# A change to a kernel

A Trainium2 kernel in Tile for eight cores. Each change is traced through the code before it is run; then its result is given, and at the end why.

## The inputs

From the reference program:

~~~python
D_MODEL = 2048
BATCH = 1
SEQ = 512
DEPTH = 1
HEAD_DIM = 64
A_HEADS = 8
A_WIDTH = A_HEADS * HEAD_DIM
DILATED_PAIRS = ((128, 1), (512, 4), (2048, 16))
B_WIDTH = 512
CONV_WIDTH = 31
C_Q_HEADS = 16
C_KV_HEADS = 2
C_WIDTH = C_Q_HEADS * HEAD_DIM
C_WINDOW = 128
MIX_WIDTH = A_WIDTH + B_WIDTH + C_WIDTH
IN_WIDTHS = (A_WIDTH, A_WIDTH, A_WIDTH,
             B_WIDTH, B_WIDTH,
             C_WIDTH, C_KV_HEADS * HEAD_DIM, C_KV_HEADS * HEAD_DIM)
IN_WIDTH = sum(IN_WIDTHS)
D_FF = -(-(8 * D_MODEL) // (3 * 256)) * 256
BLOCK = 128
EPS = 1e-6
kernel_name = "hybrid_dilated_conformer_swa_sink_block"
_drawn_inputs = setup_float32
def setup_float32(seed: int = 0) -> dict:
    key = jax.random.key(0)
    ks = jax.random.split(key, 17)
    f32 = jnp.float32
    nrm = lambda k, shp: jax.random.normal(k, shp, dtype=f32)
    return {
        "x": nrm(ks[0], (BATCH, SEQ, D_MODEL)),
        "norm1_g": 1.0 + 0.02 * nrm(ks[1], (DEPTH, D_MODEL)),
        "w_in": nrm(ks[2], (DEPTH, D_MODEL, IN_WIDTH)) * D_MODEL ** -0.5,
        "a_q_g": 1.0 + 0.02 * nrm(ks[3], (DEPTH, HEAD_DIM)),
        "a_k_g": 1.0 + 0.02 * nrm(ks[4], (DEPTH, HEAD_DIM)),
        "conv_w": nrm(ks[5], (DEPTH, CONV_WIDTH, B_WIDTH)) * CONV_WIDTH ** -0.5,
        "conv_b": 0.02 * nrm(ks[6], (DEPTH, B_WIDTH)),
        "conv_ln_g": 1.0 + 0.02 * nrm(ks[7], (DEPTH, B_WIDTH)),
        "conv_ln_b": 0.02 * nrm(ks[8], (DEPTH, B_WIDTH)),
        "c_q_g": 1.0 + 0.02 * nrm(ks[9], (DEPTH, HEAD_DIM)),
        "c_k_g": 1.0 + 0.02 * nrm(ks[10], (DEPTH, HEAD_DIM)),
        "c_sinks": 0.5 * nrm(ks[11], (DEPTH, C_Q_HEADS)),
        "w_out": nrm(ks[12], (DEPTH, MIX_WIDTH, D_MODEL)) * MIX_WIDTH ** -0.5,
        "norm2_g": 1.0 + 0.02 * nrm(ks[13], (DEPTH, D_MODEL)),
        "w_gate": nrm(ks[14], (DEPTH, D_MODEL, D_FF)) * D_MODEL ** -0.5,
        "w_up": nrm(ks[15], (DEPTH, D_MODEL, D_FF)) * D_MODEL ** -0.5,
        "w_down": nrm(ks[16], (DEPTH, D_FF, D_MODEL)) * D_FF ** -0.5,
    }
def setup_float32(seed=0):
    import zlib
    import numpy as np
    out = dict(_drawn_inputs(seed))
    spreads = {}
    factors = {'norm1_g': 6.191,
     'a_q_g': 8.0,
     'a_k_g': 8.0,
     'conv_b': 17.287,
     'conv_ln_g': 35.366,
     'conv_ln_b': 36.42,
     'c_q_g': 8.0,
     'c_k_g': 8.0,
     'c_sinks': 200.0,
     'norm2_g': 12.438}
    for name, (base, spread) in spreads.items():
        noise = np.random.default_rng([zlib.crc32(name.encode()), seed]).standard_normal(out[name].shape)
        drawn = base * np.exp(spread * noise) if base else spread * noise
        out[name] = __import__('jax').numpy.asarray(drawn.astype(out[name].dtype))
    for name, factor in factors.items():
        out[name] = (out[name] * factor).astype(out[name].dtype)
    return out
def setup_inputs():
    return {k: jnp.asarray(v).astype(jnp.bfloat16) for k, v in setup_float32(0).items()}
~~~

## The kernel

This version passes the check below.

~~~python
import contextlib
import numpy as np
import ml_dtypes
import concourse.bass as bass
from concourse import mybir
BF = mybir.dt.bfloat16
F32 = mybir.dt.float32
FR = mybir.dt.float32r
A = mybir.AluOpType
AF = mybir.ActivationFunctionType
AX = mybir.AxisListType
EPS = 1e-6
NEG = -1e30
GROUP = [list(range(8))]
ALL = ("core_a", "core_b", "hbm")
def input_shard_spec():
    return {
        "conv_w": (None, None, ALL),
        "conv_b": (None, ALL),
        "conv_ln_g": (None, ALL),
        "conv_ln_b": (None, ALL),
        "c_sinks": (None, ALL),
        "w_out": (None, None, ALL),
        "norm2_g": (None, ALL),
        "w_gate": (None, None, ALL),
        "w_up": (None, None, ALL),
        "w_down": (None, None, ALL),
    }
def _tables():
    i = np.arange(128)[:, None]
    j = np.arange(128)[None, :]
    ident = (i == j).astype(np.float32)
    ident2 = (i % 64 == np.arange(64)[None, :]).astype(np.float32)
    blk = (i // 64 == j // 64).astype(np.float32) / 64.0
    def mult(dist):
        m = ((dist >= 0) & (dist <= 128)).astype(np.float32)
        m += ((dist >= 0) & (dist % 4 == 0))
        m += ((dist >= 0) & (dist % 16 == 0))
        return m
    mC = [np.where((128 * d + i - j >= 0) & (128 * d + i - j <= 127), 0.0, NEG) for d in (1, 0)]
    ms = [mult(128 * d + i - j) for d in (3, 2, 1, 0)]
    ln = [np.where(m > 0, np.log(np.maximum(m, 1)), NEG).astype(np.float32) for m in ms]
    hi = [m.astype(ml_dtypes.bfloat16).astype(np.float32) for m in ln]
    lo = [np.where(m > 0, a - b, 0.0) for m, a, b in zip(ms, ln, hi)]
    t1 = np.concatenate([ident, ident2, blk], 1)
    t2 = np.concatenate(mC + hi + lo, 1)
    return t1.astype(ml_dtypes.bfloat16), t2.astype(ml_dtypes.bfloat16)
def kernel(tc, ins, outs):
    nc = tc.nc
    V, S, G, T = nc.vector, nc.scalar, nc.gpsimd, nc.tensor
    out = outs[0]
    t1np, t2np = _tables()
    t1d = nc.inline_tensor(t1np, name="tab1")
    t2d = nc.inline_tensor(t2np, name="tab2")
    dep_info = mybir.DependencyInfo(mybir.DependencyClass.Sync, mybir.DependencyReason.DATA)
    def after(a, b):
        tc.add_manual_dep(a.ins, b.ins.name, dep_info)
    cst = tc.sbuf_pool(name="cst", bufs=1)
    main = tc.sbuf_pool(name="main", bufs=1)
    wk = tc.sbuf_pool(name="wk", bufs=2)
    stack = contextlib.ExitStack()
    psp = tc.psum_pool(name="psp", bufs=8)
    order = tc.manual_schedule(engines={mybir.EngineType.Activation, mybir.EngineType.PE, mybir.EngineType.DVE})
    with cst as cp, main as mp, wk as wp, psp as pp, order:
        def bank():
            return pp.tile([128, 512], F32, name="bank", tag="bank")
        def bankb():
            return pp.tile([128, 1024], BF, name="bankb", tag="bank")
        t1 = cp.tile([128, 320], BF, name="t1")
        ident, ident2, blk = t1[:, 0:128], t1[:, 128:192], t1[:, 192:320]
        identr = cp.tile([128, 128], FR, name="identr")
        ones = cp.tile([128, 128], BF, name="ones")
        onesf = cp.tile([128, 128], F32, name="onesf")
        g1 = cp.tile([128, 16], F32, name="g1")
        vec = cp.tile([128, 8], F32, name="vec")
        ckg = cp.tile([128, 64], BF, name="ckg")
        sink = cp.tile([128, 2], BF, name="sink")
        qs = cp.tile([128, 2], F32, name="qs")
        skf = cp.tile([128, 2], F32, name="skf")
        nsk = cp.tile([128, 2], F32, name="nsk")
        wo = mp.tile([128, 2, 8, 256], BF, name="wo")
        wgu = mp.tile([128, 16, 1408], BF, name="wgu")
        xs = mp.tile([128, 4, 256], BF, name="xs")
        mixAB = [mp.tile([128, 256], BF, name=f"mixAB{h}") for h in range(2)]
        mixC = [mp.tile([128, 256], BF, name=f"mixC{h}") for h in range(2)]
        gAB = [mp.tile([128, 8, 256], BF, name=f"gAB{h}") for h in range(2)]
        gC = [mp.tile([128, 8, 256], BF, name=f"gC{h}") for h in range(2)]
        x1 = mp.tile([128, 2, 512], BF, name="x1")
        x1g = [mp.tile([128, 2, 256], BF, name=f"x1g{h}") for h in range(2)]
        gX = [mp.tile([128, 8, 512], BF, name=f"gX{h}") for h in range(2)]
        st1 = [mp.tile([1, 512], F32, name=f"st1{h}") for h in range(2)]
        gst1 = [mp.tile([8, 512], F32, name=f"gst1{h}") for h in range(2)]
        st2 = [mp.tile([1, 256], F32, name=f"st2{h}") for h in range(2)]
        gst2 = [mp.tile([8, 256], F32, name=f"gst2{h}") for h in range(2)]
        RB = [mp.tile([128, 256], F32, name=f"RB{h}") for h in range(2)]
        gA = [[mp.tile([128, 8, 256], BF, name=f"gA0{i}") for i in range(5)], []]
        gL = [mp.tile([128, 4, 256], BF, name="gL0"), None]
        cur = [None, 0]
        def bcast(dst, src, pattern="R p f -> S p R f", sizes=None):
            cc = cur[0]
            s = cc.sems[cur[1]]
            cur[1] += 1
            inc = cc.remote_dma_broadcast_einops(dst, src, remote_sem=s, repeat=pattern, sizes=sizes)
            cc.wait_inc(s, inc, acquire=[dst])
        def sigmoid(dst, src, tmp):
            V.tensor_scalar(tmp, src, -43.0, None, A.max)
            S.activation(tmp, tmp, AF.Exp, scale=-1.0)
            S.activation(tmp, tmp, AF.Ln, bias=1.0)
            S.activation(dst, tmp, AF.Exp, scale=-1.0)
        def fill(g, n):
            r = None
            for _ in range(n):
                r = next(g, None)
            return r
        def drain(g):
            r = None
            for v in g:
                r = v
            return r
        hooks = {}
        def gate_up(hf):
            gx = gX[hf][:].rearrange("p r (m c) -> p (r m) c", m=2)
            def finish(i, pg):
                pgv = pg[:].rearrange("p (t c) -> p t c", t=2)
                np_ = 128 if i < 5 else 64
                gu = wp.tile([128, 2, 256], BF, name="gu")
                if i < 5:
                    V.tensor_tensor(gu[:], pgv, RB[hf][:].unsqueeze(1).to_broadcast([128, 2, 256]), A.mult)
                else:
                    V.tensor_tensor(gu[0:64, 0, :], pg[0:64, 0:256], RB[hf][0:64, :], A.mult)
                    V.tensor_tensor(gu[0:64, 1, :], pg[64:128, 0:256], RB[hf][64:128, :], A.mult)
                sg = wp.tile([128, 256], F32, name="sg", tag="sg")
                sgv = sg[0:np_, :]
                sigmoid(sgv, gu[0:np_, 0, :], sgv)
                yield
                yield
                yield
                yield
                yield
                at = wp.tile([128, 256], BF, name="at")
                V.tensor_tensor(gu[0:np_, 0, :], gu[0:np_, 0, :], gu[0:np_, 1, :], A.mult)
                done = V.tensor_tensor(at[0:np_, :], gu[0:np_, 0, :], sgv, A.mult)
                if i < 5:
                    bcast(gA[hf][i][:], at[:])
                else:
                    bcast(gL[hf][:], at[0:64, :], "R (q a) f -> S (R q) a f", {"a": 4})
                for f in hooks.get((hf, i), ()):
                    after(f, done)
            fin = iter(())
            for i in range(6):
                pg = bank()
                n = 0
                for t in range(2 if i < 5 else 1):
                    c0 = t * 768 + i * 128 if i < 5 else 640
                    for k in range(16):
                        T.matmul(pg[:, t * 256:(t + 1) * 256], wgu[:, k, c0:c0 + 128], gx[:, k, :], start=k == 0, stop=k == 15)
                        n += 1
                        if n % 2 == 0:
                            next(fin, None)
                        yield
                drain(fin)
                fin = finish(i, pg)
            drain(fin)
            yield
        coll = tc.collective(
            replica_groups=GROUP,
            shared_outs=[t[:] for t in gAB + gC + gst1 + gX + gst2 + gA[0] + [gL[0]]],
            sems=18,
        )
        with tc.sbuf_pool(name="early", bufs=1) as ep, coll as cc:
            cur[:] = [cc, 0]
            hT = ep.tile([128, 16, 512], BF, name="hT")
            w = ep.tile([128, 16, 576], BF, name="w")
            t2 = ep.tile([128, 1280], BF, name="t2")
            mskC, mskH, mskL = t2[:, 0:256], t2[:, 256:768], t2[:, 768:1280]
            g1s = ep.tile([16, 128], BF, name="g1s")
            stg = ep.tile([32, 128], BF, name="stg")
            cw = ep.tile([32, 64], BF, name="cw")
            w2 = ep.tile([128, 16], F32, name="w2")
            Wd = ep.tile([128, 16, 64], BF, name="Wd")
            hp = ep.tile([128, 544], BF, name="hp")
            ss = ep.tile([128, 4], F32, name="ss")
            ssp = ep.tile([128, 4], F32, name="ssp")
            msx = ep.tile([128, 4], F32, name="msx")
            e2x = ep.tile([128, 4], F32, name="e2x")
            rs = ep.tile([128, 4], F32, name="rs")
            kss = ep.tile([128, 4], F32, name="kss")
            dgE = ep.tile([128, 4, 128], BF, name="dgE")
            qA = ep.tile([64, 512], FR, name="qA")
            kA = ep.tile([64, 512], FR, name="kA")
            qC = ep.tile([64, 2, 512], FR, name="qC")
            kC = ep.tile([64, 512], FR, name="kC")
            vA = ep.tile([128, 4, 64], BF, name="vA")
            vC = ep.tile([128, 4, 64], BF, name="vC")
            ckn = ep.tile([128, 4, 64], FR, name="ckn")
            xh = [t[:].rearrange("p (r k) c -> p r (k c)", r=2) for t in gX]
            def x(rb, c0, c1):
                return xh[rb // 2][:, rb % 2, c0:c1]
            S.dma_start(out=t1[:], in_=t1d[:, :])
            S.dma_start(out=g1s[:], in_=ins["norm1_g"][0].rearrange("(k p) -> k p", p=128))
            G.memset(stg[:], 0.0)
            G.memset(cw[:], 0.0)
            V.memset(ones[:], 1.0)
            V.memset(onesf[:], 1.0)
            V.memset(hp[:], 0.0)
            pid = nc.sync.partition_id()
            kv = nc.sync.snap(pid // 4)
            xv = ins["x"][0]
            xr = xv.rearrange("(r p) c -> p r c", p=128)
            wi = ins["w_in"][0].rearrange("(k p) c -> p k c", p=128)
            def load_w(c0, off, n, k0=0, k1=16):
                nc.sync.dma_start(out=w[:, k0:k1, c0:c0 + n], in_=wi[:, k0:k1, bass.ds(off, n)])
            def load_x(c0, c1):
                for h in range(2):
                    nc.sync.dma_start(out=xh[h][:, :, c0:c1], in_=xr[:, h * 2:h * 2 + 2, c0:c1])
            load_x(0, 512)
            load_x(512, 1024)
            load_w(0, 1536 + pid * 64, 64, 0, 8)
            load_w(64, 2048 + pid * 64, 64, 0, 8)
            load_x(1024, 1536)
            load_x(1536, 2048)
            load_w(0, 1536 + pid * 64, 64, 8, 16)
            load_w(64, 2048 + pid * 64, 64, 8, 16)
            G.dma_start(out=cw[0:31, :], in_=ins["conv_w"][0])
            G.dma_start(out=sink[:], in_=ins["c_sinks"][0:1, :].to_broadcast([128, 2]))
            G.dma_start(out=stg[0:2, :], in_=ins["norm2_g"][0].rearrange("(k p) -> k p", p=128))
            def small(q, row, c0, nm):
                q.dma_start(out=stg[row:row + 1, c0:c0 + 64], in_=ins[nm][0:1, :])
            small(G, 4, 0, "conv_b")
            small(G, 5, 0, "conv_ln_g")
            small(G, 6, 0, "conv_ln_b")
            load_w(128, 2560 + pid * 128, 128, 0, 8)
            load_w(128, 2560 + pid * 128, 128, 8, 16)
            small(nc.sync, 3, 0, "c_q_g")
            small(nc.sync, 3, 64, "c_q_g")
            small(nc.sync, 2, 0, "a_q_g")
            small(nc.sync, 2, 64, "a_k_g")
            nc.sync.dma_start(out=ckg[:], in_=ins["c_k_g"][0:1, :].to_broadcast([128, 64]))
            load_w(256, 1024 + pid * 64, 64)
            load_w(320, 3712 + kv * 64, 64)
            load_w(384, 3584 + kv * 64, 64)
            load_w(448, pid * 64, 64)
            load_w(512, 512 + pid * 64, 64)
            nc.sync.dma_start(out=t2[:], in_=t2d[:, :])
            wov = ins["w_out"][0]
            nc.sync.dma_start(out=wo[:, 1, :, :], in_=wov[1024:2048, :].rearrange("(r p) c -> p r c", p=128))
            nc.sync.dma_start(out=xs[:], in_=xr[:, :, bass.ds(pid * 256, 256)])
            nc.sync.dma_start(out=wo[0:64, 0, :, :], in_=wov[0:512, :].rearrange("(r p) c -> p r c", p=64))
            nc.sync.dma_start(out=wo[64:128, 0, :, :], in_=wov[512:1024, :].rearrange("(r p) c -> p r c", p=64))
            wgv = ins["w_gate"][0].rearrange("(k p) c -> p k c", p=128)
            wuv = ins["w_up"][0].rearrange("(k p) c -> p k c", p=128)
            gu2 = []
            for kc in range(2):
                k8 = slice(kc * 8, kc * 8 + 8)
                nc.sync.dma_start(out=wgu[:, k8, 0:256], in_=wgv[:, k8, 0:256])
                gu2.append(nc.sync.dma_start(out=wgu[:, k8, 768:1024], in_=wuv[:, k8, 0:256]))
            gu2 = []
            for kc in range(4):
                k4 = slice(kc * 4, kc * 4 + 4)
                gu2.append(nc.sync.dma_start(out=wgu[:, k4, 256:704], in_=wgv[:, k4, 256:704]))
                gu2.append(nc.sync.dma_start(out=wgu[:, k4, 1024:1408], in_=wuv[:, k4, 256:640]))
            gu2.append(nc.sync.dma_start(out=wgu[:, :, 704:768], in_=wuv[:, :, 640:704]))
            def paced(inst, n=1):
                for _ in range(n):
                    if gu2:
                        after(gu2.pop(0), inst)
            S.preload_act_table_set("natural_log_exp_and_others")
            pv = bankb()
            T.transpose(pv[:, 0:16], g1s[:, :], ident[0:16, 0:16])
            V.tensor_copy(g1[:], pv[:, 0:16])
            ug = bank()
            for c in range(4):
                for j in range(2):
                    pb = bankb()
                    for i in range(2):
                        k = c * 4 + j * 2 + i
                        for rb in range(4):
                            T.transpose(pb[:, i * 512 + rb * 128:i * 512 + (rb + 1) * 128], x(rb, k * 128, (k + 1) * 128), ident)
                    for i in range(2):
                        k = c * 4 + j * 2 + i
                        if i == 0:
                            V.tensor_scalar(hT[:, k, :], pb[:, 0:512], g1[:, k:k + 1], None, A.mult)
                        else:
                            S.activation(hT[:, k, :], pb[:, 512:1024], AF.Copy, scale=g1[:, k:k + 1])
                if c < 3:
                    V.scalar_tensor_tensor(x(3, c * 512, c * 512 + 512), x(3, c * 512, c * 512 + 512), 1.0, x(3, c * 512, c * 512 + 512), A.mult, A.mult,
                                           accum_out=ssp[:, c:c + 1])
                if c == 1:
                    for k in range(8):
                        T.matmul(ug[:], w[:, k, 0:128], hT[:, k, :], start=k == 0, stop=False)
            S.activation(x(0, 0, 2048), x(0, 0, 2048), AF.Square, accum_out=ss[:, 0:1])
            V.scalar_tensor_tensor(x(1, 0, 2048), x(1, 0, 2048), 1.0, x(1, 0, 2048), A.mult, A.mult, accum_out=ss[:, 1:2])
            def row_stats(h):
                c = slice(h * 2, h * 2 + 2)
                V.tensor_scalar(msx[:, c], ss[:, c], 1.0 / 2048, EPS, A.mult, A.add)
                S.activation(rs[:, c], msx[:, c], AF.Ln)
                S.activation(rs[:, c], rs[:, c], AF.Exp, scale=-0.5)
                V.tensor_scalar(e2x[:, c], msx[:, c], EPS, None, A.mult)
                V.tensor_tensor(dgE[:, c, :], ident.unsqueeze(1).to_broadcast([128, 2, 128]), e2x[:, c].unsqueeze(2).to_broadcast([128, 2, 128]), A.mult)
            row_stats(0)
            for k in range(8, 16):
                T.matmul(ug[:], w[:, k, 0:128], hT[:, k, :], start=False, stop=k == 15)
            def proj(c0, n0, n1):
                ps = bank()
                for k in range(16):
                    yield T.matmul(ps[:, 0:n1 - n0], w[:, k, c0:c0 + 128], hT[:, k, n0:n1], start=k == 0, stop=k == 15)
                yield ps
            def vck(h2):
                pr = bank()
                prv = pr[:, 0:384].rearrange("p (b c) -> p b c", b=2)
                for b in range(2):
                    rb = h2 * 2 + b
                    for k in range(16):
                        yield T.matmul(prv[:, b, :], hT[:, k, rb * 128:(rb + 1) * 128], w[:, k, 256:448], start=k == 0, stop=k == 15)
                yield prv
            def conv(h):
                yp = bank()
                for i in range(16):
                    yield T.matmul(yp[0:64, 0:256], Wd[:, i, :], hp[:, h * 256 + 2 * i:h * 256 + 2 * i + 256], start=i == 0, stop=i == 15)
                yield yp
            pc = proj(128, 0, 512)
            fill(pc, 8)
            tp_ = bankb()
            T.transpose(tp_[0:64, 32:64], cw[:, :], ident[0:32, 0:32])
            T.transpose(tp_[:, 0:32], stg[:, :], ident[0:32, 0:32])
            V.tensor_scalar(w2[0:64, :], tp_[0:64, 32:64:2], 1.0, None, A.mult)
            V.tensor_scalar(w2[64:128, :], tp_[0:64, 33:64:2], 1.0, None, A.mult)
            G.tensor_tensor(Wd[:], ident2.unsqueeze(1).to_broadcast([128, 16, 64]),
                            w2[:].unsqueeze(2).to_broadcast([128, 16, 64]), A.mult)
            V.tensor_copy(vec[:], tp_[:, 0:8])
            wb = {}
            def gate_a(h):
                c = slice(h * 256, h * 256 + 256)
                dgR = wa.tile([128, 2, 128], F32, name="dgR", tag="f1k", bufs=4)
                V.tensor_tensor(dgR[:], ident.unsqueeze(1).to_broadcast([128, 2, 128]), rs[:, h * 2:h * 2 + 2].unsqueeze(2).to_broadcast([128, 2, 128]), A.mult)
                rsb = bank()
                T.matmul(rsb[:, 0:256], onesf[:], dgR[:].rearrange("p a b -> p (a b)"), start=True, stop=True)
                RSB = wa.tile([128, 256], F32, name="RSB", tag="f1k", bufs=4)
                S.copy(RSB[:], rsb[:, 0:256])
                ugs = wa.tile([128, 256], F32, name="ugs", tag="f1k", bufs=4)
                V.tensor_tensor(ugs[:], ug[:, c], RSB[:], A.mult)
                th = wa.tile([64, 256], F32, name="th", tag="t64")
                sigmoid(th[:], ugs[64:128, :], th[:])
                wb[h] = ugs, th
            def gate_b(h):
                ugs, th = wb.pop(h)
                V.tensor_tensor(hp[0:64, 30 + h * 256:30 + h * 256 + 256], th[:], ugs[0:64, :], A.mult)
                a, b = (0, 286) if h == 0 else (285, 543)
                V.tensor_copy(hp[64:128, a:b], hp[0:64, a + 1:b + 1])
            wa = stack.enter_context(tc.sbuf_pool(name="wa", bufs=2, reuse_waits="tile"))
            gate_a(0)
            S.activation(x(2, 0, 2048), x(2, 0, 2048), AF.Square, accum_out=ss[:, 2:3])
            V.scalar_tensor_tensor(x(3, 1536, 2048), x(3, 1536, 2048), 1.0, x(3, 1536, 2048), A.mult, A.mult, accum_out=ssp[:, 3:4])
            V.tensor_reduce(ss[:, 3:4], ssp[:], AX.X, A.add)
            fill(pc, 8)
            psC = fill(pc, 1)
            V.tensor_scalar(qs[:], vec[:, 2:4], 0.125, None, A.mult)
            V.tensor_copy(identr[:], ident)
            V.tensor_copy(skf[:], sink[:])
            V.tensor_scalar(nsk[:], sink[:], -1.0, None, A.mult)
            gate_b(0)
            def sq_of(ps, c):
                sq = wa.tile([128, 256], BF, name="sq")
                S.activation(sq[:], ps[:, c], AF.Square)
                return sq
            def norm_stat(sq, h):
                mp_ = bank()
                T.matmul(mp_[:, 0:256], ones[:], dgE[:, h * 2:h * 2 + 2, :].rearrange("p a b -> p (a b)"), start=True, stop=False)
                T.matmul(mp_[:, 0:256], blk, sq[:], start=False, stop=True)
                r = wa.tile([128, 256], F32, name="qr", tag="f1k", bufs=4)
                S.activation(r[:], mp_[:, 0:256], AF.Ln)
                S.activation(r[:], r[:], AF.Exp, scale=-0.5)
                return r
            def qC_norm(h, r):
                c = slice(h * 256, h * 256 + 256)
                for e in range(2):
                    hs = slice(e * 64, e * 64 + 64)
                    V.scalar_tensor_tensor(qC[:, e, c], psC[hs, c], qs[hs, 1:2], r[hs, :], A.mult, A.mult)
            def qkA_norm(h, ps, r):
                c = slice(h * 256, h * 256 + 256)
                V.scalar_tensor_tensor(qA[:, c], ps[0:64, 0:256], qs[0:64, 0:1], r[0:64, :], A.mult, A.mult)
                V.scalar_tensor_tensor(kA[:, c], ps[64:128, 0:256], vec[64:128, 2:3], r[64:128, :], A.mult, A.mult)
            def ck_norm(h2, prv):
                for b in range(2):
                    rb = h2 * 2 + b
                    ks = wa.tile([128, 64], BF, name="ks")
                    S.activation(ks[:], prv[:, b, 128:192], AF.Square, accum_out=kss[:, rb:rb + 1])
                kh = kss[:, h2 * 2:h2 * 2 + 2]
                V.scalar_tensor_tensor(kh, kh, 1.0 / 64, e2x[:, h2 * 2:h2 * 2 + 2], A.mult, A.add)
                S.activation(kh, kh, AF.Ln)
                S.activation(kh, kh, AF.Exp, scale=-0.5)
                for b in range(2):
                    rb = h2 * 2 + b
                    V.scalar_tensor_tensor(ckn[:, rb, :], prv[:, b, 128:192], kss[:, rb:rb + 1], ckg[:], A.mult, A.mult)
            def ck_T(h2):
                kp = bank()
                for b in range(2):
                    T.matmul(kp[0:64, b * 128:(b + 1) * 128], ckn[:, h2 * 2 + b, :], identr[:], start=True, stop=True)
                S.copy(kC[:, h2 * 256:h2 * 256 + 256], kp[0:64, 0:256])
            def v_copy(h2, prv):
                for b in range(2):
                    rb = h2 * 2 + b
                    V.tensor_scalar(vC[:, rb, :], prv[:, b, 64:128], rs[:, rb:rb + 1], None, A.mult)
                    V.tensor_scalar(vA[:, rb, :], prv[:, b, 0:64], rs[:, rb:rb + 1], None, A.mult)
            ys = {}
            def conv_stat(h, yp):
                y = wa.tile([64, 256], BF, name="y")
                ysq = wa.tile([64, 256], BF, name="ysq", bufs=1)
                V.tensor_scalar(y[:], yp[0:64, 0:256], vec[0:64, 4:5], None, A.add)
                V.tensor_tensor(ysq[:], y[:], y[:], A.mult)
                ys[h] = y, ysq
            def conv_send(h):
                sp = bank()
                for j, t in enumerate(ys[h]):
                    T.matmul(sp[0:1, j * 256:(j + 1) * 256], ones[0:64, 0:1], t[:], start=True, stop=True)
                S.copy(st1[h][:], sp[0:1, :])
                bcast(gst1[h][:], st1[h][:], "R p f -> S (R p) f")
            ln = {}
            def ln_a(h):
                mu = bank()
                T.matmul(mu[0:64, :], onesf[0:8, 0:64], gst1[h][:], start=True, stop=True)
                mus = wa.tile([64, 256], F32, name="mus", tag="t64")
                var = wa.tile([64, 256], F32, name="var", tag="t64")
                V.tensor_scalar(mus[:], mu[0:64, 0:256], 1.0 / 512, None, A.mult)
                V.tensor_tensor(var[:], mus[:], mus[:], A.mult)
                V.scalar_tensor_tensor(var[:], mu[0:64, 256:512], 1.0 / 512, var[:], A.mult, A.subtract)
                V.tensor_scalar(var[:], var[:], 0.0, EPS, A.max, A.add)
                S.activation(var[:], var[:], AF.Ln)
                S.activation(var[:], var[:], AF.Exp, scale=-0.5)
                ln[h] = mus, var
            def ln_b(h):
                mus, var = ln[h]
                V.tensor_tensor(mus[:], ys[h][0][:], mus[:], A.subtract)
                V.tensor_tensor(mus[:], mus[:], var[:], A.mult)
                V.tensor_scalar(mus[:], mus[:], vec[0:64, 5:6], vec[0:64, 6:7], A.mult, A.add)
                sigmoid(var[:], mus[:], var[:])
            def ln_c(h):
                mus, var = ln[h]
                V.tensor_tensor(mixAB[h][64:128, :], mus[:], var[:], A.mult)
                bcast(gAB[h][64:128, :, :], mixAB[h][64:128, :])
            class Unit:
                def __init__(self, qb, dil):
                    self.qb, self.dil = qb, dil
                    self.H = 1 if dil else 2
                    self.k0 = 0 if dil else max(qb - 1, 0)
                    self.nk = (qb + 1 - self.k0) * 128
                def scores(self):
                    qb, nk, k0 = self.qb, self.nk, self.k0
                    self.sp = sp = bank()
                    if self.dil:
                        T.matmul(sp[:, 0:nk], ident, mskH[:, 512 - nk:512], start=True, stop=False)
                        T.matmul(sp[:, 0:nk], ident, mskL[:, 512 - nk:512], start=False, stop=False)
                        T.matmul(sp[:, 0:nk], qA[:, qb * 128:(qb + 1) * 128], kA[:, 0:nk], start=False, stop=True)
                        return
                    for h in range(2):
                        T.matmul(sp[:, h * nk:(h + 1) * nk], ident, mskC[:, 256 - nk:256], start=h == 0, stop=False, skip_group_check=True)
                    for h in range(2):
                        T.matmul(sp[:, h * nk:(h + 1) * nk], qC[:, h, qb * 128:(qb + 1) * 128], kC[:, k0 * 128:k0 * 128 + nk],
                                 start=False, stop=h == 1, skip_group_check=True)
                def exps(self):
                    H, nk, tag = self.H, self.nk, "CA"[self.dil]
                    spv = self.sp[:, 0:H * nk].rearrange("p (h c) -> p h c", h=H)
                    negM = wa.tile([128, H], F32, name="negM" + tag)
                    V.tensor_reduce(negM[:], spv, AX.X, A.max, negate=True)
                    if not self.dil:
                        V.tensor_tensor(negM[:], negM[:], nsk[:], A.min)
                        self.es = es = wa.tile([128, H], F32, name="es")
                        V.tensor_tensor(es[:], negM[:], skf[:], A.add)
                    self.P = wa.tile([128, H, 512 // H], BF, name="P" + tag, tag="P", bufs=3)
                    self.den = wa.tile([128, H], F32, name="den" + tag)
                    for h in range(H):
                        S.activation(self.P[:, h, 0:nk], spv[:, h, :], AF.Exp, bias=negM[:, h:h + 1], accum_out=self.den[:, h:h + 1])
                    if not self.dil:
                        S.activation(es[:], es[:], AF.Exp)
                def diag(self):
                    H, den = self.H, self.den
                    if not self.dil:
                        V.tensor_tensor(den[:], den[:], self.es[:], A.add)
                    V.reciprocal(den[:], den[:])
                    self.dg = wa.tile([128, H, 128], BF, name="dg" + "CA"[self.dil])
                    for h in range(H):
                        V.tensor_scalar(self.dg[:, h, :], ident, den[:, h:h + 1], None, A.mult)
                def turn(self):
                    H, nkb = self.H, self.nk // 128
                    tp = bank()
                    for kb in range(nkb):
                        for h in range(H):
                            o = (kb * H + h) * 128
                            T.matmul(tp[:, o:o + 128], self.P[:, h, kb * 128:(kb + 1) * 128], self.dg[:, h, :], start=True, stop=True)
                    self.pT = wa.tile([128, 512], BF, name="pT" + "CA"[self.dil], tag="pT", bufs=3)
                    n = nkb * H * 128
                    if self.dil:
                        paced(V.tensor_copy(self.pT[:, 0:n], tp[:, 0:n]))
                    else:
                        paced(S.copy(self.pT[:, 0:n], tp[:, 0:n]))
                def values(self, op):
                    n, H, nkb = self.H * 128, self.H, self.nk // 128
                    c = (self.qb % 2) * n
                    vv = vA if self.dil else vC
                    for kb in range(nkb):
                        T.matmul(op[0:64, c:c + n], vv[:, self.k0 + kb, :], self.pT[:, kb * n:kb * n + n], start=kb == 0, stop=kb == nkb - 1)
            def outC(hf, op):
                opv = op[0:64, :].rearrange("p (b h c) -> p h b c", b=2, h=2)
                for h in range(2):
                    V.tensor_copy(mixC[hf][h * 64:h * 64 + 64, :].rearrange("p (b c) -> p b c", b=2), opv[:, h])
                bcast(gC[hf][:], mixC[hf][:])
            def outA(hf, op):
                V.tensor_copy(mixAB[hf][0:64, :], op[0:64, 0:256])
                bcast(gAB[hf][0:64, :, :], mixAB[hf][0:64, :])
            po = {}
            def o_windowed(hf):
                p = po[hf] = bank()
                for m in range(2):
                    pm = p[:, m * 256:(m + 1) * 256]
                    for b in range(2):
                        T.matmul(pm[:, b * 128:(b + 1) * 128], xs[:, hf * 2 + b, m * 128:(m + 1) * 128], ident, start=m + b == 0, stop=False, skip_group_check=True)
                for m in range(2):
                    pm = p[:, m * 256:(m + 1) * 256]
                    for k in range(8):
                        yield T.matmul(pm, wo[:, 1, k, m * 128:(m + 1) * 128], gC[hf][:, k, :], start=False, stop=False, skip_group_check=True)
            def o_rest(hf):
                for m in range(2):
                    pm = po[hf][:, m * 256:(m + 1) * 256]
                    for k in range(8):
                        yield T.matmul(pm, wo[:, 0, k, m * 128:(m + 1) * 128], gAB[hf][:, k, :], start=False, stop=m == 1 and k == 7, skip_group_check=True)
            def x1_send(hf):
                pv_ = po[hf][:].rearrange("p (m c) -> p m c", m=2)
                i_ = V.tensor_tensor(x1g[hf][:], pv_, vec[:, 0:2].unsqueeze(2).to_broadcast([128, 2, 256]), A.mult)
                bcast(gX[hf][:], x1g[hf][:].rearrange("p m r -> p (m r)"))
                sq1 = wp.tile([128, 512], BF, name="sq1", bufs=1)
                S.activation(sq1[:], po[hf][:], AF.Square)
                S.copy(x1[:, :, hf * 256:hf * 256 + 256], pv_)
                return sq1
            def x1_stat(hf, sq1):
                sps = bank()
                for m in range(2):
                    T.matmul(sps[0:1, 0:256], ones[:, 0:1], sq1[:, m * 256:(m + 1) * 256], start=m == 0, stop=m == 1)
                V.tensor_copy(st2[hf][:], sps[0:1, 0:256])
                bcast(gst2[hf][:], st2[hf][:], "R p f -> S (R p) f")
            def rb_tile(hf):
                rs2 = bank()
                T.matmul(rs2[:, 0:256], onesf[0:8, :], gst2[hf][:], start=True, stop=True)
                rt = wp.tile([128, 256], F32, name="rt", tag="sg")
                V.tensor_scalar(rt[:], rs2[:, 0:256], 1.0 / 2048, EPS, A.mult, A.add)
                S.activation(rt[:], rt[:], AF.Ln)
                S.activation(RB[hf][:], rt[:], AF.Exp, scale=-0.5)
            c0_ = slice(0, 256)
            c1_ = slice(256, 512)
            cv0, cv1 = conv(0), conv(1)
            v0, v1 = vck(0), vck(1)
            a0, a1 = proj(448, 0, 256), proj(448, 256, 512)
            sqc = sq_of(psC, c0_)
            fill(v0, 16)
            r = norm_stat(sqc, 0)
            yp = fill(cv0, 17)
            prv = fill(v0, 17)
            conv_stat(0, yp)
            qC_norm(0, r)
            ck_norm(0, prv)
            conv_send(0)
            psA = fill(a0, 17)
            sqa = sq_of(psA, c0_)
            row_stats(1)
            ck_T(0)
            C = [Unit(qb, False) for qb in range(4)]
            D = [Unit(qb, True) for qb in range(4)]
            C[0].scores()
            C[1].scores()
            C[0].exps()
            r = norm_stat(sqa, 0)
            v_copy(0, prv)
            C[1].exps()
            qkA_norm(0, psA, r)
            fill(v1, 8)
            C[0].diag()
            C[0].turn()
            fill(v1, 8)
            D[0].scores()
            D[1].scores()
            C[1].diag()
            C[1].turn()
            op = bank()
            C[0].values(op)
            D[0].exps()
            D[1].exps()
            fill(v1, 8)
            C[1].values(op)
            outC(0, op)
            D[0].diag()
            D[0].turn()
            prv1 = fill(v1, 9)
            ln_a(0)
            D[1].diag()
            D[1].turn()
            op = bank()
            D[0].values(op)
            fill(a1, 8)
            D[1].values(op)
            outA(0, op)
            ln_b(0)
            psA1 = fill(a1, 9)
            ck_norm(1, prv1)
            sqc = sq_of(psC, c1_)
            sqa = sq_of(psA1, c0_)
            ln_c(0)
            r = norm_stat(sqc, 1)
            qC_norm(1, r)
            gate_a(1)
            ck_T(1)
            v_copy(1, prv1)
            oc0 = o_windowed(0)
            fill(oc0, 8)
            r = norm_stat(sqa, 1)
            gate_b(1)
            qkA_norm(1, psA1, r)
            fill(oc0, 8)
            yp = fill(cv1, 17)
            conv_stat(1, yp)
            drain(o_rest(0))
            sq1 = x1_send(0)
            conv_send(1)
            C[2].scores()
            C[3].scores()
            x1_stat(0, sq1)
            C[2].exps()
            C[3].exps()
            D[2].scores()
            C[2].diag()
            C[2].turn()
            D[2].exps()
            op = bank()
            C[2].values(op)
            C[3].diag()
            C[3].turn()
            C[3].values(op)
            outC(1, op)
            D[3].scores()
            gl = gate_up(0)
            fill(gl, 10)
            rb_tile(0)
            D[3].exps()
            D[2].diag()
            D[2].turn()
            fill(gl, 8)
            op = bank()
            D[2].values(op)
            D[3].diag()
            fill(gl, 4)
            D[3].turn()
            ln_a(1)
            fill(gl, 8)
            D[3].values(op)
            outA(1, op)
            ln_b(1)
            fill(gl, 20)
            ln_c(1)
            oc1 = o_windowed(1)
            fill(gl, 10)
            drain(oc1)
            fill(gl, 24)
            drain(o_rest(1))
            sq1 = x1_send(1)
            fill(gl, 10)
            x1_stat(1, sq1)
            fill(gl, 30)
            rb_tile(1)
            drain(gl)
            stack.close()
        with tc.sbuf_pool(name="late", bufs=1, reuse_waits="tile") as lp:
            gA[1] = [lp.tile([128, 8, 256], BF, name=f"gA1{i}") for i in range(5)]
            gL[1] = lp.tile([128, 4, 256], BF, name="gL1")
            gO = [lp.tile([128, 8, 256], BF, name=f"gO{i}") for i in range(4)]
            wd = lp.tile([128, 8, 5, 256], BF, name="wd")
            wdl = lp.tile([128, 4, 256], BF, name="wdl")
            wdv = ins["w_down"][0].rearrange("(r f) c -> r f c", r=8)
            for r in range(8):
                i_ = r // 2
                hooks.setdefault((1, i_), []).extend([
                    nc.sync.dma_start(out=wd[:, r, :, :], in_=wdv[r, 0:640, :].rearrange("(i p) c -> p i c", p=128)),
                    nc.sync.dma_start(out=wdl[r * 16:r * 16 + 16, :, :], in_=wdv[r, 640:704, :].rearrange("(p a) c -> p a c", a=4))])
            hooks.clear()
            coll2 = tc.collective(
                replica_groups=GROUP,
                shared_outs=[t[:] for t in gA[1] + [gL[1]] + gO],
                sems=10,
            )
            with coll2 as cc:
                cur[:] = [cc, 0]
                drain(gate_up(1))
                for rb in range(4):
                    hf, r0 = rb // 2, (rb % 2) * 128
                    pd = bank()
                    n = 0
                    for i in range(5):
                        for r_ in range(8):
                            T.matmul(pd[:, 0:256], gA[hf][i][:, r_, r0:r0 + 128], wd[:, r_, i, :], start=n == 0, stop=False)
                            n += 1
                    for m in range(2):
                        T.matmul(pd[:, m * 128:(m + 1) * 128], x1[:, m, rb * 128:(rb + 1) * 128], ident, start=False, stop=False)
                    for a in range(4):
                        T.matmul(pd[:, 0:256], gL[hf][:, a, r0:r0 + 128], wdl[:, a, :], start=False, stop=a == 3)
                    ob = wp.tile([128, 256], BF, name="ob")
                    V.tensor_copy(ob[:], pd[:, 0:256])
                    bcast(gO[rb][:], ob[:])
                    nc.sync.dma_start(out=out[0, rb * 128:(rb + 1) * 128, :].rearrange("p (r c) -> p r c", r=8), in_=gO[rb][:])
~~~

## The check

Each version is built for the chip and then run in the instruction-level simulator with its race detector on. The run must end, and the outputs must be finite and agree with the reference within bounds. A version can fail by a data race, a semaphore race, a deadlock, NaN or inf, wrong values, a read of memory that it has not written, or a refusal by the build. The simulator fills memory that was never written with NaN and refuses most reads of bytes that still belong to an earlier tile. Tile gives a tile its slot at its first write; tiles of one tag take their slots in the order in which the code first writes them, while other ready work may be reordered; a deadlock over slots is found when the kernel is built.

## Change 1, to the kernel above

~~~diff
--- before.py
+++ after.py
@@ -193,9 +193,9 @@
             vA = ep.tile([128, 4, 64], BF, name="vA")
             vC = ep.tile([128, 4, 64], BF, name="vC")
             ckn = ep.tile([128, 4, 64], FR, name="ckn")
-            xh = [t[:].rearrange("p (r k) c -> p r (k c)", r=2) for t in gX]
+            xh = wgu[:].rearrange("p k c -> p (k c)")[:, 0:8192].rearrange("p (r c) -> p r c", r=4)
             def x(rb, c0, c1):
-                return xh[rb // 2][:, rb % 2, c0:c1]
+                return xh[:, rb, c0:c1]
             S.dma_start(out=t1[:], in_=t1d[:, :])
             S.dma_start(out=g1s[:], in_=ins["norm1_g"][0].rearrange("(k p) -> k p", p=128))
             G.memset(stg[:], 0.0)
@@ -211,9 +211,9 @@
             def load_w(c0, off, n, k0=0, k1=16):
                 nc.sync.dma_start(out=w[:, k0:k1, c0:c0 + n], in_=wi[:, k0:k1, bass.ds(off, n)])
             def load_x(c0, c1):
-                for h in range(2):
-                    nc.sync.dma_start(out=xh[h][:, :, c0:c1], in_=xr[:, h * 2:h * 2 + 2, c0:c1])
-            load_x(0, 512)
+                nc.sync.dma_start(out=xh[:, :, c0:c1], in_=xr[:, :, c0:c1])
+            load_x(0, 256)
+            load_x(256, 512)
             load_x(512, 1024)
             load_w(0, 1536 + pid * 64, 64, 0, 8)
             load_w(64, 2048 + pid * 64, 64, 0, 8)
@@ -250,12 +250,12 @@
             wgv = ins["w_gate"][0].rearrange("(k p) c -> p k c", p=128)
             wuv = ins["w_up"][0].rearrange("(k p) c -> p k c", p=128)
             gu2 = []
-            for kc in range(2):
+            for kc in (1, 0):
                 k8 = slice(kc * 8, kc * 8 + 8)
                 nc.sync.dma_start(out=wgu[:, k8, 0:256], in_=wgv[:, k8, 0:256])
                 gu2.append(nc.sync.dma_start(out=wgu[:, k8, 768:1024], in_=wuv[:, k8, 0:256]))
             gu2 = []
-            for kc in range(4):
+            for kc in (3, 2, 1, 0):
                 k4 = slice(kc * 4, kc * 4 + 4)
                 gu2.append(nc.sync.dma_start(out=wgu[:, k4, 256:704], in_=wgv[:, k4, 256:704]))
                 gu2.append(nc.sync.dma_start(out=wgu[:, k4, 1024:1408], in_=wuv[:, k4, 256:640]))
~~~

### Trace

1. The diff by hunk.
   - Hunk 1: `xh` changes from two views of the `gX` tiles to one view of `wgu`: flatten (k c), take columns 0:8192, split as r=4 by c=2048. `x(rb, c0, c1)` indexes it directly.
   - Hunk 2: `load_x` becomes one DMA covering four row blocks; the first call is split into (0,256) and (256,512).
   - Hunk 3: the first `wgu` loads go kc=1 then 0, and the second group goes kc=3,2,1,0. The `gu2` list is appended in the new order.
   - No PSUM bank, semaphore count, pool tag or tile shape changes.

2. Shapes. `wgu` is [128, 16, 1408], so the flattened row holds 22528 bf16 elements. 0:8192 is inside, and 4·2048 = 8192 splits evenly. Rows k=0..4 use 7040 elements, and the remaining 1152 lie in k=5. Each `x(rb, c0, c1)` is one contiguous run in dim 1 with all 128 partitions in dim 0, so no later dim steps a partition, as the Trainium skill requires on its SBUF page. Each start is a multiple of 2 bytes. The widest access, `x(3, 1536, 2048)`, ends at 3·2048+2048 = 8192. In bounds.

3. Who writes x before it is read? `xr` is "(r p) c -> p r c" with r=4, and `xh[:, :, c0:c1]` is [128, 4, n], so the sides match. Calls: 0:256, 256:512, 512:1024, 1024:1536, 1536:2048, every column of every row block.
   - First trip, c=0, j=0: k=0,1 reads columns 0:256, written by the first DMA. j=1 reads 256:512, written by the second.
   - Middle trip, c=2: 1024:1536, third block.
   - Last trip, c=3, k=15: 1920:2048, last call.
   - `x(0, 0, 2048)` in the Square needs all five.
   These are ordinary read-after-write pairs on one tile, for which the semaphores are generated. No column is left as NaN.

4. In-place squares. `V.scalar_tensor_tensor(x(3, c * 512, c * 512 + 512), ...)` overwrites row block 3, columns c·512 onward, after the transposes of chunk c read them. Chunk c+1 reads other columns. After c=2, 0:1536 is squared; 1536:2048 is squared later into `ssp[:, 3:4]`, after the c=3 transposes. Square of x(0), x(1) and x(2) also follows all transposes in code order, and PE, ACT and DVE keep that order. Cross-engine write-after-read is tracked on `wgu`. The values of hT and ss match those of the earlier layout.

5. Can the weight loads overwrite x while it is still used? The first load is now `wgu[:, 8:16, 0:256]`, elements from 8·1408 = 11264 up, beyond 8192. The kc=0 loads, `wgu[:, 0:8, 0:256]` and `768:1024`, do overlap x. They are traced after every x access: the last are `S.activation(x(2, 0, 2048), ...)` and `V.scalar_tensor_tensor(x(3, 1536, 2048), ...)`.
   Correction on order: in the text these weight DMAs are written before the transposes. The `gu2` loops come right after `xs` and `wo`, whereas the transposes start after `S.preload_act_table_set`.

6. That correction matters. Dependencies come from the access history in the order in which instructions are traced. In code order the sequence on elements 0..8191 is: `load_x` writes x; the `wgu` loads write w_gate and w_up over the same elements; then `T.transpose(..., x(rb, ...), ident)` reads. Does any line move the loads after the reads? The `after` calls are only `paced`, which hold a `gu2` DMA behind a pT copy. They add an edge and do not re-trace the DMA. So the reads become readers of the weight data, not of x.

7. First trip by hand. c=0, j=0, k=0, rb=0 reads `x(0, 0, 128)`, elements 0:128 of the row, which are `wgu[:, 0, 0:128]`. The last traced writer is the kc=0 load `wgu[:, k8, 0:256]` with k8 = 0:8. That transpose waits for w_gate data and would transpose it in place of x. At k=2, rb=0, it reads elements 256:384, that is `wgu[:, 0, 256:384]`. Its last traced writer is `wgu[:, k4, 256:704]` with k4 = 0:4, the seventh entry appended to the second `gu2` list.

8. Which instruction releases that entry? The second list is, in order: kc=3 gate, kc=3 up, kc=2 gate, kc=2 up, kc=1 gate, kc=1 up, kc=0 gate, kc=0 up, then the 704:768 load. `paced` pops one per `turn`, in the order C0, C1, D0, D1, C2, C3, D2, D3. Entry seven is therefore held by `after(gu2.pop(0), inst)` behind the pT copy of D[2].turn. Entry eight is held behind D[3].turn, and entries five and six (k4 = 4:8, also overlapping x up to k=5) behind C[2].turn and C[3].turn.

9. Does D[2]'s pT copy need the transposes? Its `tp` comes from `self.P`, from `scores`, which read `qA` and `kA`. These come from `psA1`, from `proj(448, 256, 512)` over `hT[:, k, :]` for all 16 k, and `hT[:, 2, :]` is copied from the `pb` holding the k=2 transposes. The chain closes: transpose k=2 waits for the kc=0 gate load; that load waits for the D[2] pT copy; that copy waits for hT k=2. PE is also held in code order, so everything behind the k=2 transposes stops too. In the earlier version `x` lay in `gX`, which these loads never touch, so the forward edges of `paced` closed no loop.

10. Could the queue order rescue it? No. The load cannot be issued before the copy, and the transpose cannot start before the load, on any schedule. Swapping kc order only changes which `turn` holds which piece; with the ascending order kc=0 gate would sit behind C[0].turn and the loop would still exist.

11. Remaining places. `gX` is now first written by the broadcast, as `gAB` and `gC` already are, and it stays in `shared_outs`. `gate_up` still sees every column loaded: 0:256, 256:704, 704:768, 768:1024, 1024:1408. No tile grows, so space is unchanged.

12. Weighing. Two faults come from the same place: x reads are written after the weight loads into the same bytes. Wrong values would follow if the loads were unpaced, since hT would be built from w_gate and w_up. The paced loads make a cycle that is certain on every schedule, and it stops the kernel before any output is compared. The forecast is a deadlock, most likely found while the kernel is scheduled at build; wrong values are the second possibility.

Verdict before the run: it deadlocks (chance of passing: 4 in 100).

### Result

The version deadlocked.

~~~text
concourse.bass_interp.DeadlockException: Deadlock detected!
Core 0, ins I-225, InstDMACopy from kernel.py::260 deadlocked waiting for instruction I-569, InstTensorCopy from kernel.py::495 to complete in instruction I-225
Core 0, ins I-226, InstDMACopy from kernel.py::261 deadlocked waiting for instruction I-597, InstTensorCopy from kernel.py::495 to complete in instruction I-226
Core 0, ins I-227, InstDMACopy from kernel.py::260 deadlocked waiting for instruction I-630, InstTensorCopy from kernel.py::493 to complete in instruction I-227
Core 0, ins I-228, InstDMACopy from kernel.py::261 deadlocked waiting for instruction I-656, InstTensorCopy from kernel.py::493 to complete in instruction I-228
Core 0, ins I-229, InstDMACopy from kernel.py::260 deadlocked waiting for instruction I-864, InstTensorCopy from kernel.py::495 to complete in instruction I-229
Core 0, ins I-230, InstDMACopy from kernel.py::261 deadlocked waiting for instruction I-884, InstTensorCopy from kernel.py::495 to complete in instruction I-230
Core 0, ins I-231, InstDMACopy from kernel.py::260 deadlocked waiting for instruction I-925, InstTensorCopy from kernel.py::493 to complete in instruction I-231
Core 0, ins I-232, InstDMACopy from kernel.py::261 deadlocked waiting for instruction I-951, InstTensorCopy from kernel.py::493 to complete in instruction I-232
Core 0, ins I-241, InstMatmult from kernel.py::278 deadlocked waiting for instruction I-231, InstDMACopy from kernel.py::260 to complete in instruction I-241
Core 0, ins I-242, InstMatmult from kernel.py::278 deadlocked waiting for instruction I-232, InstDMACopy
~~~

## Trying a fix

Steps 6 to 9 found it: `I-231` at line 260 waits for `I-925`, and `I-241` at line 278 waits for `I-231`. The message is cut after `I-242`. Loads covering x must be traced after its last use; non-overlapping `kc=1` loads can stay early.

~~~diff
--- before.py
+++ after.py
@@ -250,15 +250,9 @@
             wgv = ins["w_gate"][0].rearrange("(k p) c -> p k c", p=128)
             wuv = ins["w_up"][0].rearrange("(k p) c -> p k c", p=128)
-            gu2 = []
-            for kc in (1, 0):
+            def load_gu(kc):
                 k8 = slice(kc * 8, kc * 8 + 8)
                 nc.sync.dma_start(out=wgu[:, k8, 0:256], in_=wgv[:, k8, 0:256])
-                gu2.append(nc.sync.dma_start(out=wgu[:, k8, 768:1024], in_=wuv[:, k8, 0:256]))
-            gu2 = []
-            for kc in (3, 2, 1, 0):
-                k4 = slice(kc * 4, kc * 4 + 4)
-                gu2.append(nc.sync.dma_start(out=wgu[:, k4, 256:704], in_=wgv[:, k4, 256:704]))
-                gu2.append(nc.sync.dma_start(out=wgu[:, k4, 1024:1408], in_=wuv[:, k4, 256:640]))
-            gu2.append(nc.sync.dma_start(out=wgu[:, :, 704:768], in_=wuv[:, :, 640:704]))
+                nc.sync.dma_start(out=wgu[:, k8, 768:1024], in_=wuv[:, k8, 0:256])
+            load_gu(1)
             def paced(inst, n=1):
                 for _ in range(n):
@@ -353,4 +347,11 @@
             V.scalar_tensor_tensor(x(3, 1536, 2048), x(3, 1536, 2048), 1.0, x(3, 1536, 2048), A.mult, A.mult, accum_out=ssp[:, 3:4])
             V.tensor_reduce(ss[:, 3:4], ssp[:], AX.X, A.add)
+            load_gu(0)
+            gu2 = []
+            for kc in (3, 2, 1, 0):
+                k4 = slice(kc * 4, kc * 4 + 4)
+                gu2.append(nc.sync.dma_start(out=wgu[:, k4, 256:704], in_=wgv[:, k4, 256:704]))
+                gu2.append(nc.sync.dma_start(out=wgu[:, k4, 1024:1408], in_=wuv[:, k4, 256:640]))
+            gu2.append(nc.sync.dma_start(out=wgu[:, :, 704:768], in_=wuv[:, :, 640:704]))
             fill(pc, 8)
             psC = fill(pc, 1)
~~~

Every transpose and square of x now precedes, in the trace, each load into bytes 0:8192 of its elements, so the loads wait for the readers. All nine `gu2` entries exist before the first `turn`, and the eight paced ones are released before `gate_up(0)` reaches i=2. No size or semaphore count changes. The remaining risk is the Sync queue's new order, or a value fault that the deadlock hid; both look small. Chance of passing: 88 in 100.

The patched version passed the check.

The run confirms that the patch cures the fault: the loads over x now follow its readers. It was not run on a chip. "bytes 0:8192 of its elements" should say elements 0:8192. It gives up early loading of rows 6 and 7 with `load_gu(0)`, though x ends in row 5; splitting that load would be another mend, not tried here. Neither moved group was tested alone.

## Why change 1 failed

Tile takes dependencies from the order in which the code writes accesses, so a load written above the readers of an aliased buffer comes before them, and a manual edge on that load delays those readers too. Here the copies that release the paced loads need `hT`, which is built from those same reads. Before the change the same loads were harmless because x lay in `gX`, which they never touch.

On a chip. The build stops while the instructions are being ordered, so no program exists and nothing reaches a chip.

The trace in hindsight. Steps 6 to 9 decided it, and step 8's pairing of loads and turns agrees with the message. PE stops earlier than at step 9's k=2, however: at k=0, `rb=1` reads `wgu[:, 1, 640:768]`, which entry seven partly writes, and `rb=2` reads `wgu[:, 2, 1280:1408]`, which entry eight writes. That fits `I-241` waiting for `I-231` and `I-242` being listed with `I-232`.

Step 3, "ordinary read-after-write pairs", is false: the weight loads are the last traced writers of all 8192 elements. For the same reason step 4's "values of hT and ss match" is false. Step 5's "traced after every x access" is false, and the second paragraph of step 5 corrects it. Step 6's "only `paced`" is false: `gate_up` also has `after(f, done)`, inert since `hooks` is empty.

Step 12's second fault, weights read as x, is absent from the patched version. Step 11's "`gate_up` still sees every column loaded" is false for the failing order: the in-place squares of x are written after the loads and would overwrite the weights in elements 0:8192. The patched version writes those loads after the squares. Step 2's "widest access" is only the one that ends highest; `x(0, 0, 2048)` is wider.

Step 10's ascending-order case was not run.

To carry over. When a buffer is aliased onto a tile that later receives other data, check that the later loads covering the alias are written after the last access to the alias, and follow any manual dependency on them back to see whether it needs that alias.
